# A change to a kernel

A Trainium2 kernel in raw Bass. Each change is traced through the code before it is run; then its result is given, and at the end why.

## The inputs

From the reference program:

~~~python
D_MODEL = 1024
BATCH = 1
SEQ = 512
DEPTH = 1
HEAD_DIM = 64
N_HEADS = D_MODEL // HEAD_DIM
N_HEADS_A = N_HEADS // 2
N_HEADS_B = N_HEADS - N_HEADS_A
DILATED_CONFIGS = ((128, 1), (512, 4), (2048, 16))
BLOCK = 128
KV_RANK = D_MODEL // 8
IDX_HEADS = 8
IDX_DIM = 64
IDX_SCALE = (IDX_HEADS * IDX_DIM) ** -0.5
TOPK_MAX = 256
D_FF = -(-8 * D_MODEL // (3 * 256)) * 256
EPS = 1e-6
SPLITS = (N_HEADS_A * HEAD_DIM, N_HEADS_A * HEAD_DIM, N_HEADS_A * HEAD_DIM,
          N_HEADS_B * HEAD_DIM, KV_RANK,
          IDX_HEADS * IDX_DIM, IDX_DIM, IDX_HEADS)
D_IN = sum(SPLITS)
D_MIX = 2 * D_MODEL
D_CONV = D_MIX // 2
D_LRU = D_MIX - D_CONV
CONV_GROUPS = 8
LRU_HEADS = 8
LRU_HEAD_DIM = D_LRU // LRU_HEADS
CONV_KERNEL = 31
SHORT_CONV = 4
LRU_C = 8.0
D_IN_2 = 3 * D_CONV + 2 * D_LRU
_drawn_inputs = setup_inputs
def setup_inputs(seed=0):
    out = dict(first_inputs(seed))
    for name, value in second_inputs(seed + 1).items():
        if name != "x":
            out[name + "_2"] = value
    return out
def setup_inputs(seed=0):
    import zlib
    import numpy as np
    out = dict(_drawn_inputs(seed))
    spreads = {}
    factors = {'b_ada': 3.321,
     'g_attn': 3.475,
     'kv_norm_g': 8.0,
     'g_ffn': 8.0,
     'dw_b_2': 6.475,
     'cln_g_2': 3.789,
     'cln_b_2': 8.0,
     'pw2_b_2': 7.011,
     'br_2': 46.048,
     'bi_2': 8.0}
    for name, (base, spread) in spreads.items():
        noise = np.random.default_rng([zlib.crc32(name.encode()), seed]).standard_normal(out[name].shape)
        drawn = base * np.exp(spread * noise) if base else spread * noise
        out[name] = __import__('jax').numpy.asarray(drawn.astype(out[name].dtype))
    for name, factor in factors.items():
        out[name] = (out[name] * factor).astype(out[name].dtype)
    return out
~~~

## The kernel

This version passes the check below. Parts that the changes do not touch are left out, as marked.

~~~python
from contextlib import ExitStack
import concourse.bass as bass
from concourse import mybir
F32 = mybir.dt.float32
F32R = mybir.dt.float32r
ALU = mybir.AluOpType
ACT = mybir.ActivationFunctionType
P = 128
T = 512
TT = T // P
D = 1024
KD = D // P
D_FF = 2816
KF = D_FF // P
# ... lines 15 to 19 left out
NCOL = 256
CONV = 31
SHORT = 4
PADV, PADL = CONV - 1, SHORT - 1
QSCALE = -(HD ** -0.5)
IDX_SCALE = (8 * 64) ** -0.5
W_IN_COLS = [2304, 2048, 2560, 1536, 1792, 0, 256, 512, 768, 1024, 1280]
N_IN = len(W_IN_COLS)
C_OUT = N_IN
C_GU = C_OUT + 4
C_DOWN = C_GU + 2 * (D_FF // NCOL)
C_IN2 = C_DOWN + 12
# ... lines 32 to 36 left out
ADA_FIRST, ADA_ATT, ADA_OUT, ADA_LOOP, ADA_DOWN = 8, 16, 20, 24, 35
# ... lines 38 to 42 left out
ADA_LATE = [ADA_DOWN] + list(range(ADA_OUT, ADA_LOOP))
# ... lines 44 to 71 left out
ADA_ORD = {c: n for n, c in enumerate(list(range(ADA_FIRST, ADA_OUT)) + list(range(ADA_LOOP, ADA_DOWN)) + ADA_LATE)}
ADA_DVE = ADA_ORD[ADA_LOOP]
ADA_ACC = [o % 4 if o < ADA_ORD[ADA_ATT] else o % 2 for o in range(ADA_DVE)]
ADA_ITEMS = KD
# ... lines 76 to 78 left out
GATE_BANK = (4, 5)
MEAN_AFTER, VAR_AFTER = 1, 3
MEAN_BANK = 6
def square_bank(k):
# ... lines 83 to 89 stand in the diff
        ("final_g_2", 8), ("cln_g_2", 8), ("cln_b_2", 8), ("pw2_b_2", 8), ("sc_b_2", 8), ("dw_b_2", 8),
        ("br_2", 8), ("bi_2", 8), ("lam_2", 8), ("sc_w_2", 32), ("pad", 48), ("dw_w_2", 248)]
VROW = {}
# ... lines 93 to 98 left out
def build(nc, a, out):
    with ExitStack() as ctx:
# ... lines 101 to 110 left out
        def sem(name):
            return ctx.enter_context(nc.semaphore(name))
        xT, _ = fixed("xT", [P, KD, T])
        act_hi, at_hi = fixed("act_hi", [P, KD, T], F32R)
        act_lo, at_lo = fixed("act_lo", [P, KD, T], F32R)
# ... lines 116 to 118 left out
        tmp = [fixed(f"tmp{b}", [P, T])[0] for b in range(4)]
        rstd, _ = fixed("rstd", [P, T])
        ident, _ = fixed("ident_sb", [P, P])
        ones, _ = fixed("ones", [P, P])
        vcol, _ = fixed("vcol", [P, 512])
        mod, _ = fixed("mod", [P, 72])
        scale1, _ = fixed("scale1", [P, 4, KD])
        c_sb, _ = fixed("c_sb", [P, 2, KD])
        c_act, _ = fixed("c_act", [P, 2, KD])
        eps, _ = fixed("eps", [P, 2])
# ... lines 129 to 132 left out
        cols, _ = fixed("norm_columns", [P, 8, TT], at=at_negmax)
# ... lines 134 to 136 left out
        nothing, _ = fixed("nothing", [P, 8], at=at_expinv)
# ... lines 138 to 201 left out
        psum = ctx.enter_context(nc.psum_tensor("bank", [P, 8, 512], F32))
        bank = [psum[:, b, :] for b in range(8)]
# ... lines 204 to 206 left out
        def modc(j):
            return mod[:, j:j + 1]
        SH1, SC1, GA1, SH2, SC2, GA2, SH3, SC3, GA3 = (KD * j for j in range(9))
# ... lines 210 to 218 left out
        s_lo = sem("w_lo_ready")
        s_wused = sem("w_used")
# ... lines 221 to 226 left out
        s_late_ada = [sem(f"late_ada_loaded{b}") for b in range(len(ADA_LATE))]
# ... lines 228 to 245 left out
        s_gsqused = sem("gained_squares_added")
        s_col = sem("column_sums_ready")
        s_diag = sem("diagonal_ready")
# ... lines 249 to 254 stand in the diff
        s_csum = sem("conv_added_up")
        s_sd = sem("deviation_ready")
        s_u = sem("scaled_ready")
        s_ahi = sem("act_hi_ready")
        s_alo = sem("act_lo_ready")
# ... lines 260 to 291 left out
        s_guacc = sem("gu_acc_ready")
# ... lines 293 to 295 left out
        s_fflo = sem("ff_lo_ready")
        s_x1 = sem("first_block_done")
        s_xf = sem("x_normed")
        s_i2acc = sem("in2_acc_ready")
# ... lines 300 to 344 left out
        def _(sp):
# ... lines 346 to 354 left out
            def ada_dma(c):
# ... lines 356 to 364 left out
                src = w.rearrange("(p t) c -> p t c", t=KD)[:, :, j * NCOL:(j + 1) * NCOL]
# ... lines 366 to 371 left out
            def w_in_dma(n):
                c0 = W_IN_COLS[n]
# ... lines 374 to 448 left out
            for s in range(2 * TT):
                half, t = divmod(s, TT)
                cols = slice(half * D // 2, (half + 1) * D // 2)
# ... lines 452 to 528 left out
        def _(pe):
            def chunk_ready(n):
                pe.wait_ge(s_lo, n + 1)
            def normed_parts(j, k):
                pe.wait_ge(s_alo, KD * j + k + 1)
            def tile(dst, b, cols, n_k, rhs_hi, rhs_lo, first=True, last=True, wait=None, halfway=None):
# ... lines 535 to 544 left out
            def abreast(tiles, j, ks=range(KD)):
                for k in ks:
                    normed_parts(j, k)
                    for dst, b, cols, ready in tiles:
                        wh, wl = w_hi[b][:, k, cols], w_lo[b][:, k, cols]
                        pe.matmul(dst, wh, act_hi[:, k, :], start=(k == 0), stop=False)
                        pe.matmul(dst, wh, act_lo[:, k, :], start=False, stop=False)
                        mm = pe.matmul(dst, wl, act_hi[:, k, :], start=False, stop=(k == KD - 1))
                        if k == KD - 1:
                            mm.then_inc(ready, 1)
            def tile_tokens(dst, b, cols, t, wait=None):
                ts = slice(t * P, (t + 1) * P)
                for k in range(KD):
                    if wait:
                        wait(k)
                    ah, al = act_hi[:, k, ts], act_lo[:, k, ts]
                    pe.matmul(dst, ah, w_hi[b][:, k, cols], start=(k == 0), stop=False)
                    pe.matmul(dst, ah, w_lo[b][:, k, cols], start=False, stop=False)
                    mm = pe.matmul(dst, al, w_hi[b][:, k, cols], start=False, stop=(k == KD - 1))
                return mm
            norms = [0]
# ... lines 566 to 585 stand in the diff
                for m in range(2):
                    for s in range(2):
                        mm = pe.matmul(bank[7][:, 2 * c + m:2 * c + m + 1],
                                       ada_acc[ADA_ACC[o]][:, s, m * P:(m + 1) * P], ones[:, 0:1], start=(s == 0), stop=(s == 1))
                mm.then_inc(s_adamm, 1)
            def late_products(b):
                c = ADA_LATE[b]
                pe.wait_ge(s_adaacc, ADA_ORD[c] + 1)
                for m in range(2):
                    q = 2 * (c - ADA_OUT) + m
                    for s in range(2):
                        mm = pe.matmul(bank[5][:, q:q + 1], late_acc(b)[:, s, m * P:(m + 1) * P], ones[:, 0:1],
# ... lines 598 to 681 left out
            for n in range(N_IN):
# ... lines 683 to 687 left out
                if n == 0:
                    chunk_ready(1)
                    dst = [acc_bank()[:] for _ in range(4)]
# ... lines 691 to 699 left out
                elif n >= 9:
                    for tp in range(2):
                        dst = acc_bank()
# ... lines 703 to 799 left out
            def first_out(k):
# ... lines 801 to 803 left out
                b, cols = C_OUT % 2, slice(0, P)
# ... lines 805 to 829 left out
            for t in range(1, KD):
                n = C_OUT + t // 2
                if t % 2 == 0:
                    pe.wait_ge(s_lo, n + 1)
                if t >= 4:
                    pe.wait_ge(s_res, t - 3)
                tile(bank[(t + 2) % 4][:], n % 2, slice((t % 2) * P, (t % 2 + 1) * P), KD, hi, lo).then_inc((s_racc, s_wused)[t % 2], 1)
                while ada_at[0] < ADA_OUT and ADA_ITEMS * (ada_at[0] - ADA_ATT + 1) <= ADA_TILE * t:
# ... lines 838 to 841 left out
            def gu_modulations(j):
                pe.wait_ge(s_adaacc, j + (ADA_DVE + 1))
                for m in range(2):
                    mm = pe.matmul(bank[5][:, bass.ds(j * 2 + (2 * (ADA_LOOP - ADA_OUT) + m), 1)],
                                   ada2_acc[:, m * P:(m + 1) * P], ones[:, 0:1], start=True, stop=True)
# ... lines 847 to 854 stand in the diff
                for q in range(2):
                    b = (C_GU + q) % 2
                    pe.wait_ge(s_lo, j * 2 + (C_GU + q + 1))
                    for m in range(2):
                        pe.wait_ge((s_silu, s_up)[q], j * 2 + (1 + m))
                        tile(bank[2 * q + m][:], b, slice(m * P, (m + 1) * P), KD, hi, lo).then_inc((s_guacc, s_wused)[m], 1)
                gu_modulations(j)
            pe.wait_ge(s_silu, 2 + KF)
            pe.wait_ge(s_up, 2 + KF)
            pe.wait_ge(s_fflo, 2 + KF)
            for m2 in range(KD // 2):
                for g, (k0, kn) in enumerate(((0, 8), (8, 8), (16, 6))):
                    n = C_DOWN + 3 * m2 + g
                    pe.wait_ge(s_lo, n + 1)
                    for m in range(2):
# ... lines 870 to 875 left out
                        if m == 1:
                            mm.then_inc(s_wused, 1)
                        elif g == 2:
                            mm.then_inc(s_racc, 1)
                if m2 == 0:
                    for b in range(len(ADA_LATE)):
                        late_products(b)
# ... lines 883 to 890 stand in the diff
                    b = (C_IN2 + q) % 2
                    pe.wait_ge(s_lo, j * 2 + (C_IN2 + q + 1))
                    for m in range(2):
                        pe.wait_ge((s_sig, s_v)[q], j * 2 + (1 + m))
                        tile(bank[2 * q + m][:], b, slice(m * P, (m + 1) * P), KD, hi, lo).then_inc((s_i2acc, s_wused)[m], 1)
            pe.wait_ge(s_lruw, 32)
            def gate_products(k):
                pe.wait_ge(s_xs, 2 * SHORT * (k // 2 + 1))
                for g in range(2):
                    if k:
                        pe.wait_ge((s_r, s_i)[g], k)
                    pe.matmul(bank[GATE_BANK[g]][:], (wr, wi)[g][:, k, :], tmp[k % 2][:],
                              start=True, stop=True).then_inc(s_gmm, 1)
            for slot in range(KD, C_LRU - C_IN2):
                n = C_IN2 + slot
                pe.wait_ge(s_lo, n + 1)
                for m in range(2):
                    t = 2 * (slot - KD) + m
# ... lines 909 to 912 left out
                    tile(bank[t % 4][:], n % 2, slice(m * P, (m + 1) * P), KD, hi, lo).then_inc((s_i2acc, s_wused)[m], 1)
# ... lines 914 to 916 left out
            def residual_tile(n0, t, rhs_hi, rhs_lo, free, ready):
                n = n0 + t // 2
                if t % 2 == 0:
                    pe.wait_ge(s_lo, n + 1)
                free(t)
                tile(bank[t % 4][:], n % 2, slice((t % 2) * P, (t % 2 + 1) * P), KD, rhs_hi, rhs_lo,
                     wait=ready if t == 0 else None).then_inc((s_racc, s_wused)[t % 2], 1)
# ... lines 924 to 938 left out
            with pe.Fori(0, 2) as j:
                for q in range(2):
                    b = (C_PW2 + q) % 2
                    pe.wait_ge(s_lo, j * 2 + (C_PW2 + q + 1))
                    for m in range(2):
                        pe.wait_ge(s_res, 3 * KD - 3 + 2 * q + m)
                        pe.wait_ge(s_yc, j * 4 + (2 * q + m + 1))
                        tile(bank[2 * q + m][:], b, slice(m * P, (m + 1) * P), KD,
                             lambda k: ln_hi[:, k, :], lambda k: ln_lo[:, k, :],
                             wait=(lambda k: pe.wait_ge(s_lnlo, k + 1)) if (q, m) == (0, 0) else None).then_inc((s_pacc, s_wused)[m], 1)
# ... lines 949 to 965 left out
        def _(act):
            def hi_part(n, b, half):
                act.wait_ge(s_stage[b], half * 16 + 16)
                if not isinstance(n, int) or n >= 2:
                    act.wait_ge(s_wused, n - 1)
# ... lines 971 to 975 left out
            nc.scalar.activation(nothing[:, 4:5], eps[:, 0:1], ACT.Sqrt)
# ... lines 977 to 979 left out
            for t in range(0, TT, 2):
                act.wait_ge(s_x[t], 16)
                nc.scalar.activation(x_sq[:, t, :], x_nat[:, t, :], ACT.Square, accum_out=cols[:, 7, t:t + 1]).then_inc(s_xsq, 1)
            act.wait_ge(s_xsq, TT // 2)
            act.wait_ge(s_xsqo, TT // 2)
            nc.scalar.activation(cols[:, 0, :], cols[:, 7, :], ACT.Sqrt, bias=eps[:, 0:1], scale=1.0 / D).then_inc(s_sd, 1)
            for k in range(0, KD, 2):
# ... lines 987 to 993 stand in the diff
                for k in range(KD):
                    ready(k)
                    if gains:
                        if 2 <= k < KD - 1:
                            act.wait_ge(s_gsqused, k - 1)
                        dst = tmp[2] if k == 0 else tmp[3] if k == KD - 1 else bank[6]
                        nc.scalar.activation(dst[:], xT[:, k, :], ACT.Square, scale=gains2[:, 1, k:k + 1]).then_inc(s_gsq, 1)
                    if 3 <= k < KD - 1:
                        act.wait_ge(s_sqused, (KD - 2) * (j - 1) + k - 2)
                    dst = rstd if k == 0 else tmp[1] if k == KD - 1 else bank[square_bank(k)]
# ... lines 1004 to 1024 stand in the diff
            for j in range(len(ADA_PAIRS)):
                for o in (2 * j, 2 * j + 1):
                    act.wait_ge(s_adadir, o + 1)
# ... lines 1028 to 1031 left out
                for k in (2 * j, 2 * j + 1):
                    act.wait_ge(s_u, k + 1)
                    nc.scalar.activation(act_hi[:, k, :], tmp[k % 2][:], ACT.Identity, bias=modc(SH1 + k)).then_inc(s_ahi, 1)
            tiles = [0]
            firsts = [0]
            def arrived(n, last):
                if last:
                    act.wait_ge(s_wused, n + 1)
# ... lines 1040 to 1042 left out
            def take(n, last, dst, src, scale=1.0):
# ... lines 1044 to 1057 left out
            for n in range(N_IN):
                if n == 0:
                    act.wait_ge(s_stage[0], 32)
                    act.wait_ge(s_wused, 1)
# ... lines 1062 to 1112 left out
            def exponentials(s, n):
# ... lines 1114 to 1116 left out
                nc.scalar.activation(probs[s % 4][:, 0:n], tmp[s % 2][:, 0:n], ACT.Exp, bias=negmax[:, s:s + 1],
                                     scale=-1.0, accum_out=expsum[:, s:s + 1]).then_inc(s_exp, 1)
# ... lines 1119 to 1133 left out
            for tick in range(N_U + 10):
# ... lines 1135 to 1141 left out
                if 0 <= tick - 4 < N_A and UNITS[tick - 4][2] == TT - 1:
                    g = UNITS[tick - 4][1]
                    act.wait_ge(s_pv, through(tick - 4))
                    nc.scalar.activation(act_hi[:, g, :], bank[A_OUT[g % 2]][:], ACT.Copy).then_inc(s_mhi, 1)
# ... lines 1146 to 1151 left out
                if N_A <= tick - 9 < N_U and UNITS[tick - 9][2] == TT - 1:
# ... lines 1153 to 1155 left out
                    nc.scalar.activation(act_hi[half, 4 + h // 2, :], bank[3][half, :], ACT.Copy).then_inc(s_mhi, 1)
            def after(n):
                if n + 2 < C_END:
                    hi_part(n + 2, n % 2, (n + 2) // 2)
            def out_tile(k):
                if k % 2 and k < KD - 1:
                    after(C_OUT + k // 2)
                act.wait_ge(s_res, k + 1)
# ... lines 1164 to 1170 stand in the diff
                for q in range(2):
                    for m in range(2):
                        if q == 0:
                            act.wait_ge((s_guacc, s_wused)[m], j * 2 + (1, C_GU + 1)[m])
                            act.wait_ge(s_up, j * 2 + (1 + m))
                            nc.scalar.activation(tmp[m][:], bank[m][:], ACT.Silu).then_inc(s_silu, 1)
                    hi_part(j * 2 + (C_GU + q + 2), (C_GU + q) % 2, j + (C_GU + q + 2) // 2)
# ... lines 1178 to 1180 left out
            nc.scalar.activation(lam_t[:, 1, :], lam_t[:, 0, :], ACT.Exp, scale=-1.0).then_inc(s_lama, 1)
# ... lines 1182 to 1184 left out
            def down_tile(k):
                for g in ((2,) if k % 2 else (0, 1)):
                    if k < KD - 1:
                        after(C_DOWN + 3 * (k // 2) + g)
                act.wait_ge(s_res, KD + k + 1)
# ... lines 1190 to 1198 stand in the diff
                for q in range(2):
                    if q == 0:
                        for m in range(2):
                            act.wait_ge((s_i2acc, s_wused)[m], j * 2 + (1, C_IN2 + 1)[m])
                            act.wait_ge(s_v, j * 2 + (1 + m))
                            nc.scalar.activation(tmp[m][:], bank[m][:], ACT.Sigmoid).then_inc(s_sig, 1)
                    hi_part(j * 2 + (C_IN2 + q + 2), (C_IN2 + q) % 2, j + (C_IN2 + q + 2) // 2)
            def lru_gates(p):
                for k in (2 * p, 2 * p + 1):
# ... lines 1208 to 1211 left out
                    nc.scalar.activation(decay[m][:], bank[GATE_BANK[0]][:], ACT.Sigmoid, bias=col("br_2", k)).then_inc(s_r, 1)
                    act.wait_ge(s_gmm, 2 * k + 2)
                    nc.scalar.activation(tmp[2 + m][:], bank[GATE_BANK[1]][:], ACT.Sigmoid, bias=col("bi_2", k)).then_inc(s_i, 1)
                for k in (2 * p, 2 * p + 1):
                    act.wait_ge(s_r, k + 1)
                    nc.scalar.activation(l_pad[:, k, 0:T], decay[k % 2][:], ACT.Tanh, scale=lam_t[:, 5, k:k + 1]).then_inc(s_th, 1)
                for k in (2 * p, 2 * p + 1):
                    act.wait_ge(s_th, k + 1)
                    nc.scalar.activation(decay[k % 2][:], decay[k % 2][:], ACT.Exp, scale=lam_t[:, 4, k:k + 1]).then_inc(s_a, 1)
# ... lines 1221 to 1225 left out
            def lru_mult(p):
                for k in (2 * p, 2 * p + 1):
                    act.wait_ge(s_m, k + 1)
                    nc.scalar.activation(l_pad[:, k, 0:T], l_pad[:, k, 0:T], ACT.Sqrt).then_inc(s_mt, 1)
# ... lines 1230 to 1234 left out
            for slot in range(KD, C_LRU - C_IN2):
                n = C_IN2 + slot
                dst, func, lead = ((l_pad, ACT.Copy, PADL), (lgate, ACT.Silu, 0), (cgate, ACT.Silu, 0))[(slot - KD) // 4]
                for m in range(2):
                    act.wait_ge(*((s_wused, n + 1) if m else (s_i2acc, slot + 1)))
# ... lines 1240 to 1281 left out
        def _(dve):
# ... lines 1283 to 1299 left out
            steps = [0]
            def ada_step(c, t):
# ... lines 1302 to 1310 left out
                src, w = (ada_stage[c] if late is None else late_stage[late])[:, t, :], c_act[:, 0 if c < ADA1 else 1, t:t + 1]
# ... lines 1312 to 1318 left out
                else:
                    dve.wait_ge(s_adastep, steps[0] - 1)
                    i = V.scalar_tensor_tensor(part if t < KD - 2 else acc[:, t % 2, :], src, w, part, ALU.mult, ALU.add)
                i.then_inc(s_adaacc if t == KD - 1 else s_adastep, 1)
                steps[0] += t < KD - 1
            dve.wait_ge(s_cact, 1)
            norms = [0]
            def add_squares(k, gained=False):
# ... lines 1327 to 1329 left out
                if gained:
# ... lines 1331 to 1333 left out
                    V.tensor_tensor(tmp[2][:], bank[6][:], tmp[2][:], ALU.add).then_inc(s_gsqused, 1)
# ... lines 1335 to 1337 left out
                V.tensor_tensor(rstd[:], bank[square_bank(k)][:], rstd[:], ALU.add).then_inc(s_sqused, 1)
            sds, links = [0], [0]
            def link(i):
                links[0] += 1
                i.then_inc(s_colstep, 1)
                dve.wait_ge(s_colstep, links[0])
# ... lines 1344 to 1367 stand in the diff
            link(V.reciprocal(cols[:, 1, :], cols[:, 0, :]))
            dve.wait_ge(s_ident, 16)
            diagonal(rstd, 1, s_diag)
            for k in range(1, KD, 2):
                dve.wait_ge(s_xt, k + 1)
                V.tensor_copy(xT[:, k, :], bank[X_BANK[k]][:]).then_inc(s_xTo, 1)
            dve.wait_ge(s_hi, 2)
            dve.wait_ge(s_lo, 1)
            V.tensor_tensor(w_lo[1][:], w_stage[1][:], w_hi[1][:].bitcast(F32), ALU.subtract).then_inc(s_lo, 1)
            nm = [0]
            def fold(gain, sc, slot):
                nm[0] += 1
                V.scalar_tensor_tensor(scale1[:, slot, :], mod[:, sc:sc + KD], 1.0,
                                       vcol[:, VROW[gain]:VROW[gain] + KD], ALU.add, ALU.mult).then_inc(s_mod, 1)
            halves = lambda t, j: t[:, 0:2 * KD].rearrange("p (s k) -> p s k", s=2)[:, :, 2 * j:2 * j + 2]
            dve.wait_ge(s_spread, 1)
# ... lines 1384 to 1386 left out
            for j in range(len(ADA_PAIRS)):
# ... lines 1388 to 1394 left out
                for k in (2 * j, 2 * j + 1):
                    if k >= 2:
                        dve.wait_ge(s_alo, k - 1)
                    V.scalar_tensor_tensor(tmp[k % 2][:], xT[:, k, :], scale1[:, 0, k:k + 1], bank[4][:],
                                           ALU.mult, ALU.mult).then_inc(s_u, 1)
                for k in (2 * j, 2 * j + 1):
                    dve.wait_ge(s_ahi, k + 1)
                    V.scalar_tensor_tensor(act_lo[:, k, :], tmp[k % 2][:], modc(SH1 + k),
                                           act_hi[:, k, :].bitcast(F32), ALU.add, ALU.subtract).then_inc(s_alo, 1)
# ... lines 1404 to 1406 left out
            V.tensor_tensor(w_lo[0][:, :, P:NCOL], w_stage[0][:, :, P:NCOL], w_hi[0][:, :, P:NCOL].bitcast(F32),
                            ALU.subtract).then_inc(s_lo, 1)
            nm[0] += 1
            V.memset(nothing[:, 5:6], 0.0).then_inc(s_mod, 2)
            ada_done = [0]
            def ada_more(count, chunks):
                for _ in range(count):
                    c, t = divmod(ada_done[0], ADA_ITEMS)
                    if c < len(chunks):
                        ada_step(chunks[c], t)
                        ada_done[0] += 1
            def score_sum(p, m):
                i, g = PAIRS[p]
                h, n, s = 2 * g + m, P * (i + 1), 2 * p + m
                src, w = bank[logit_banks(p)[m]][:, 0:n], wi_sb[:, i, h:h + 1]
# ... lines 1422 to 1493 left out
            def normalise(v):
# ... lines 1495 to 1497 left out
                V.reciprocal(expinv[:, s0:s1], expsum[:, s0:s1]).then_inc(s_inv, 1)
# ... lines 1499 to 1503 left out
            def low_pair(g):
                dve.wait_ge(s_mhi, g + 1)
                V.tensor_tensor(act_lo[:, g, :], bank[A_OUT[g % 2]][:], act_hi[:, g, :].bitcast(F32), ALU.subtract).then_inc(s_mlo, 1)
            def low(h):
                half, k = slice(HD * (h % 2), HD * (h % 2) + HD), 4 + h // 2
                dve.wait_ge(s_mhi, NH // 2 + h + 1)
                V.tensor_tensor(act_lo[half, k, :], bank[3][half, :], act_hi[half, k, :].bitcast(F32), ALU.subtract).then_inc(s_mlo, 1)
            for tick in range(N_U + 10):
# ... lines 1512 to 1517 left out
                if N_A <= tick - 9 < N_U and UNITS[tick - 9][2] == TT - 1:
                    low(UNITS[tick - 9][1])
            dve.wait_ge(s_mod, 3)
            added = [0]
            def residual(n0, gain, groups=1, gained=False, turn=0, between=0, chunks=()):
                r0 = added[0]
                added[0] += KD
                for k in range(KD + 1):
                    ada_more(between, chunks)
                    if k < KD:
                        dve.wait_ge(*((s_wused, n0 + groups * (k // 2 + 1)) if k % 2 else (s_racc, (r0 + k) // 2 + 1)))
                        V.scalar_tensor_tensor(xT[:, k, :], bank[(k + turn) % 4][:], gain(k), xT[:, k, :], ALU.mult, ALU.add).then_inc(s_res, 1)
                    if k >= 1:
                        add_squares(k - 1, gained)
            def residual_2(n0, r0, t):
                dve.wait_ge(*((s_wused, n0 + t // 2 + 1) if t % 2 else (s_racc, (r0 + t) // 2 + 1)))
                V.scalar_tensor_tensor(xT[:, t, :], bank[t % 4][:], scale1[:, 3, t:t + 1], xT[:, t, :],
                                       ALU.mult, ALU.add).then_inc(s_res, 1)
            ada_done[0] = 0
            residual(C_OUT, lambda k: modc(GA1 + k), turn=2, between=ADA_TILE, chunks=list(range(ADA_ATT, ADA_OUT)))
            dve.wait_ge(s_adamm, ADA_DVE)
            ms = slice(2 * ADA_ATT, 2 * ADA_OUT)
# ... lines 1540 to 1549 stand in the diff
            with dve.Fori(0, KF // 2) as j:
                dve.wait_ge(s_adaloop, j * 16 + 16)
                dve.wait_ge(s_adamm, j + ADA_DVE)
                for t in range(KD):
                    src, w = ada2_stage[:, t, :], c_act[:, 1, t:t + 1]
                    if t == 0:
                        V.tensor_scalar(bank[4][:, 0:NCOL], src, w, None, ALU.mult).then_inc(s_adastep, 1)
                    else:
                        dve.wait_ge(s_adastep, j * (KD - 1) + (ada_steps + t))
                        V.scalar_tensor_tensor(ada2_acc[:] if t == KD - 1 else bank[4][:, 0:NCOL], src, w, bank[4][:, 0:NCOL],
                                               ALU.mult, ALU.add).then_inc(s_adaacc if t == KD - 1 else s_adastep, 1)
                for m in range(2):
                    dve.wait_ge(s_silu, j * 2 + (3 + m))
                    dve.wait_ge((s_guacc, s_wused)[m], j * 2 + (2, C_GU + 2)[m])
                    dve.wait_ge(s_fflo, j * 2 + (1 + m))
                    V.tensor_tensor(tmp[2 + m][:], bank[2 + m][:], tmp[m][:], ALU.mult).then_inc(s_up, 1)
                for m in range(2):
                    dve.wait_ge(s_up, j * 2 + (3 + m))
                    V.tensor_copy(ff_hi[:, bass.ds(j * 2 + m, 1), :], tmp[2 + m][:].rearrange("p (o t) -> p o t", o=1)).then_inc(s_ffhi, 1)
                for m in range(2):
                    dve.wait_ge(s_ffhi, j * 2 + (1 + m))
                    V.tensor_tensor(ff_lo[:, bass.ds(j * 2 + m, 1), :], tmp[2 + m][:].rearrange("p (o t) -> p o t", o=1),
                                    ff_hi[:, bass.ds(j * 2 + m, 1), :].bitcast(F32), ALU.subtract).then_inc(s_fflo, 1)
            dve.wait_ge(s_adamm, ADA_DVE + KF // 2)
            ms = slice(2 * ADA_LOOP, 2 * ADA_DOWN)
# ... lines 1575 to 1584 stand in the diff
            L = lambda r: lam_t[:, r, :]
            ls = [0]
            def lam_link(i):
                ls[0] += 1
# ... lines 1589 to 1594 left out
            lam_link(V.reciprocal(L(6), L(0)))
# ... lines 1596 to 1598 left out
            lam_link(V.tensor_tensor(L(5), L(5), L(1), ALU.mult))
            lam_link(V.tensor_tensor(L(6), L(6), L(5), ALU.add))
            lam_link(V.tensor_scalar(L(7), lam, -1.0, 0.0, ALU.mult, ALU.max))
            lam_link(V.tensor_tensor(L(6), L(6), L(7), ALU.add))
# ... lines 1603 to 1608 stand in the diff
            for m0, m1 in ((2 * ADA_OUT, 2 * ADA_LOOP), (2 * ADA_DOWN, 72)):
                V.tensor_tensor(mod[:, m0:m1], bank[5][:, m0 - 2 * ADA_OUT:m1 - 2 * ADA_OUT], vcol[:, m0:m1], ALU.add).then_inc(s_mod, 1)
            dve.wait_ge(s_mod, 10)
# ... lines 1612 to 1623 stand in the diff
            V.memset(v_pad[:, :, 0:PADV], 0.0).then_inc(s_v, 1)
            V.memset(l_pad[:, :, 0:PADL], 0.0).then_inc(s_v, 1)
            taps = [(k, tap) for p in range(KD // 2) for tap in range(CONV) for k in (2 * p, 2 * p + 1)]
            taps_done = [0]
            def convolve(count):
                for _ in range(min(count, len(taps) - taps_done[0])):
                    k, tap = taps[taps_done[0]]
                    src, w = v_pad[:, k, tap:tap + T], col("dw_w_2", 8 * tap + k)
# ... lines 1632 to 1634 left out
                    if tap == 0:
                        dve.wait_ge(s_v, 2 + k + 1)
                        V.tensor_scalar(acc, src, w, col("dw_b_2", k), ALU.mult, ALU.add).then_inc(s_conv, 1)
                    else:
                        V.scalar_tensor_tensor(conv[:, k, :] if tap == CONV - 1 else acc, src, w, acc,
                                               ALU.mult, ALU.add).then_inc(s_conv, 1)
                    taps_done[0] += 1
            for k in range(KD):
                dve.wait_ge(s_sig, 2 + k + 1)
                dve.wait_ge(*((s_wused, C_IN2 + k + 1) if k % 2 else (s_i2acc, k + 2)))
                V.tensor_tensor(v_pad[:, k, PADV:PADV + T], bank[2 + k % 2][:], tmp[k % 2][:], ALU.mult).then_inc(s_v, 1)
# ... lines 1646 to 1648 left out
            def short_conv(p):
                for tap in range(SHORT):
                    for k in (2 * p, 2 * p + 1):
                        src = l_pad[:, k, tap:tap + T]
# ... lines 1653 to 1666 left out
            for p in range(KD // 2):
                ks = (2 * p, 2 * p + 1)
                convolve(TAPS_A[p])
                for k in ks:
                    dve.wait_ge(s_i, k + 1)
                    dve.wait_ge(s_xs, 2 * SHORT * (p + 1))
                    V.tensor_tensor(tmp[2 + k % 2][:], tmp[2 + k % 2][:], tmp[k % 2][:], ALU.mult).then_inc(s_gx, 1)
# ... lines 1674 to 1679 left out
                for k in ks:
                    dve.wait_ge(s_mt, k + 1)
                    dve.wait_ge(s_gx, k + 1)
                    V.tensor_tensor(tmp[2 + k % 2][:], tmp[2 + k % 2][:], l_pad[:, k, 0:T], ALU.mult).then_inc(s_bx, 1)
                for k in ks:
                    dve.wait_ge(s_bx, k + 1)
                    V.tensor_tensor_scan(hidden[k % 2][:], decay[k % 2][:], tmp[2 + k % 2][:], 0.0, ALU.mult, ALU.add).then_inc(s_scan, 1)
# ... lines 1687 to 1689 left out
            for k in range(1, KD):
                if k >= 2:
                    dve.wait_ge(s_csum, k - 1)
                V.tensor_tensor(tmp[3][:], (conv[:, 0, :] if k == 1 else tmp[3][:]), conv[:, k, :], ALU.add).then_inc(s_csum, 1)
# ... lines 1694 to 1699 left out
                if k >= 1:
                    add_squares(k - 1)
            add_squares(KD - 1)
# ... lines 1703 to 1709 stand in the diff
                    if k >= 2:
                        dve.wait_ge(s_lns, k - 1)
                    V.scalar_tensor_tensor(tmp[k % 2][:], conv[:, k, :], col("cln_g_2", k), bank[4][:], ALU.mult, ALU.mult).then_inc(s_lnu, 1)
                if k >= 1:
                    dve.wait_ge(s_lns, k)
                    V.tensor_copy(ln_hi[:, k - 1, :], tmp[2 + (k - 1) % 2][:]).then_inc(s_lnhi, 1)
                    dve.wait_ge(s_lnhi, k)
                    V.tensor_tensor(ln_lo[:, k - 1, :], tmp[2 + (k - 1) % 2][:], ln_hi[:, k - 1, :].bitcast(F32), ALU.subtract).then_inc(s_lnlo, 1)
# ... lines 1718 to 1723 left out
            for k in range(KD):
                dve.wait_ge(*((s_wused, C_PW2 + k // 2 + 1) if k % 2 else (s_pacc, k // 2 + 1)))
                if k >= 2:
                    dve.wait_ge(s_yclo, k - 1)
                V.scalar_tensor_tensor(tmp[k % 2][:], bank[k % 4][:], col("pw2_b_2", k), cgate[:, k, :], ALU.add, ALU.mult).then_inc(s_yc, 1)
                dve.wait_ge(s_yc, 4 + k + 1)
                V.tensor_copy(act_hi[:, k, :], tmp[k % 2][:]).then_inc(s_ychi, 1)
                dve.wait_ge(s_ychi, k + 1)
                V.tensor_tensor(act_lo[:, k, :], tmp[k % 2][:], act_hi[:, k, :].bitcast(F32), ALU.subtract).then_inc(s_yclo, 1)
            for t in range(KD + 1):
                if t < KD:
# ... lines 1735 to 1742 stand in the diff
NCONST = 4
CKV_STEPS = 2 * TT + 1
TOP_STEPS = 3 + (TOPK // 8) * 6 + 6
# ... lines 1746 to 1751 left out
_OUT = (1, T, D)
# ... lines 1753 to 1789 left out
~~~

## The check

Each version is built for the chip and then run in the instruction-level simulator with its race detector on. The run must end, and the outputs must be finite and agree with the reference within bounds. A version can fail by a data race, a semaphore race, a deadlock, NaN or inf, wrong values, a read of memory that it has not written, or a refusal by the build. The simulator fills memory that was never written with NaN and refuses most reads of bytes that still belong to an earlier tile.

## Change 1, to the kernel above

~~~diff
--- before.py
+++ after.py
@@ -83,7 +83,7 @@
     return 4 + k % 2
 LN_CHUNKS = (3,)
 RES_AT = (3, 5, 7)
-WARM = 4
+WARM_COLUMNS, WARM_SPREAD = 2, 6
 TAPS_V, TAPS_LX, TAPS_BEFORE = 31, 16, 26
 TAPS_A, TAPS_B = (10, 10, 10, 10), (10, 10, 10, 18)
 VECS = [("b_ada", 48), ("mod_b_2", 24), ("g_attn", 8), ("g_ffn", 8), ("g_final", 8), ("norm_g_2", 8),
@@ -249,6 +249,7 @@
         s_spread = sem("rstd_spread")
         s_gcol = sem("gained_sums_ready")
         s_sdg = sem("gained_deviation_ready")
+        s_rc = sem("inverse_columns_ready")
         s_g2 = sem("gains_squared")
         s_gains = sem("shifted_gains_ready")
         s_colstep = sem("column_step")
@@ -566,20 +567,38 @@
             def keep_warm(count, b):
                 for _ in range(count):
                     pe.matmul(bank[b][:, 0:P], ones[:], ones[:], start=True, stop=True)
+            spreads = [0]
             def square_sums(gained=False, idle=3):
                 norms[0] += 1
                 j = norms[0]
+                def sums(b, src, opens, closes):
+                    for t in range(TT):
+                        mm = pe.matmul(bank[b][:, t:t + 1], src[:, t * P:(t + 1) * P], ones[:, 0:1],
+                                       start=(opens and t == 0), stop=closes, skip_group_check=True)
+                    return mm
+                plain = 0 if gained else 6
                 if gained:
                     pe.wait_ge(s_gsqused, KD - 2)
-                    pe.matmul(bank[5][:], ones[:], tmp[2][:], start=True, stop=False)
+                    sums(7, tmp[2], True, False)
                 pe.wait_ge(s_sqused, (KD - 2) * j)
-                pe.matmul(bank[4][:], ones[:], rstd[:], start=True, stop=False)
+                sums(plain, rstd, True, False)
                 if gained:
                     pe.wait_ge(s_gsq, KD)
-                    pe.matmul(bank[5][:], ones[:], tmp[3][:], start=False, stop=True).then_inc(s_gcol, 1)
+                    sums(7, tmp[3], False, True).then_inc(s_gcol, 1)
                 pe.wait_ge(s_sq, KD * j)
-                pe.matmul(bank[4][:], ones[:], tmp[1][:], start=False, stop=True).then_inc(s_col, 1)
-                keep_warm(WARM, idle)
+                sums(plain, tmp[1], False, True).then_inc(s_col, 1)
+                keep_warm(WARM_COLUMNS, idle)
+                if gained:
+                    spread(6, 7)
+                spread(4, 5)
+                keep_warm(WARM_SPREAD, idle)
+            def spread(b, c):
+                spreads[0] += 1
+                pe.wait_ge(s_rc, spreads[0])
+                for t in range(TT):
+                    mm = pe.matmul(bank[b][:, t * P:(t + 1) * P], cols[:, c, t:t + 1].to_broadcast([P, P]), ident[:],
+                                   start=True, stop=True)
+                mm.then_inc(s_spread, 1)
             def ada_products(c):
                 o = ADA_ORD[c]
                 pe.wait_ge(s_adaacc, o + 1)
@@ -847,8 +866,12 @@
                 mm.then_inc(s_adamm, 1)
             b0, b1 = C_GU % 2, (C_GU + 1) % 2
             low, high = slice(0, P), slice(P, 2 * P)
+            pe.wait_ge(s_lo, C_GU + 1)
+            two, third = [(bank[0][:], b0, low, s_guacc), (bank[1][:], b0, high, s_wused)], [(bank[2][:], b1, low, s_guacc)]
+            abreast(two, 1, range(KD // 2))
             pe.wait_ge(s_lo, C_GU + 2)
-            abreast([(bank[0][:], b0, low, s_guacc), (bank[1][:], b0, high, s_wused), (bank[2][:], b1, low, s_guacc)], 1)
+            abreast(third, 1, range(KD // 2))
+            abreast(two + third, 1, range(KD // 2, KD))
             tile(bank[3][:], b1, high, KD, hi, lo).then_inc(s_wused, 1)
             gu_modulations(0)
             with pe.Fori(1, KF // 2) as j:
@@ -883,8 +906,13 @@
             square_sums(gained=True)
             pe.wait_ge(s_res, 2 * KD)
             b0, b1 = C_IN2 % 2, (C_IN2 + 1) % 2
+            pe.wait_ge(s_lo, C_IN2 + 1)
+            two, third = [(bank[0][:], b0, low, s_i2acc), (bank[1][:], b0, high, s_wused)], [(bank[2][:], b1, low, s_i2acc)]
+            abreast(two, 2, range(KD // 2))
+            pe.wait_ge(s_alo, 3 * KD)
             pe.wait_ge(s_lo, C_IN2 + 2)
-            abreast([(bank[0][:], b0, low, s_i2acc), (bank[1][:], b0, high, s_wused), (bank[2][:], b1, low, s_i2acc)], 2)
+            abreast(third, 2, range(KD // 2))
+            abreast(two + third, 2, range(KD // 2, KD))
             tile(bank[3][:], b1, high, KD, hi, lo).then_inc(s_wused, 1)
             with pe.Fori(1, KD // 2) as j:
                 for q in range(2):
@@ -987,7 +1015,7 @@
                 act.wait_ge(s_xt, k + 1)
                 nc.scalar.activation(xT[:, k, :], bank[X_BANK[k]][:], ACT.Copy).then_inc(s_xTr, 1)
             norms = [0]
-            def squares(ready, src=None, gains=False, between=None, behind=None):
+            def squares(ready, src=None, gains=False, between=None):
                 norms[0] += 1
                 j = norms[0]
                 nc.scalar.activation(nothing[:, 4:5], eps[:, 0:1], ACT.Sqrt)
@@ -1004,21 +1032,18 @@
                     nc.scalar.activation(dst[:], (src or xT)[:, k, :], ACT.Square).then_inc(s_sq, 1)
                 if gains:
                     act.wait_ge(s_gcol, 1)
-                    nc.scalar.activation(bank[6][:], bank[5][:], ACT.Sqrt, bias=eps[:, 1:2], scale=1.0 / D).then_inc(s_sdg, 1)
-                if behind:
-                    behind()
+                    nc.scalar.activation(cols[:, 6, :], bank[7][:, 0:TT], ACT.Sqrt, bias=eps[:, 1:2], scale=1.0 / D).then_inc(s_sdg, 1)
                 if between:
                     between()
                 act.wait_ge(s_col, j)
-                d = bank[7 if gains else 5]
-                nc.scalar.activation(d[:], bank[4][:], ACT.Sqrt, bias=eps[:, 0:1], scale=1.0 / D).then_inc(s_sd, 1)
+                nc.scalar.activation(cols[:, 4, :], bank[0 if gains else 6][:, 0:TT], ACT.Sqrt, bias=eps[:, 0:1], scale=1.0 / D).then_inc(s_sd, 1)
             splits = [0]
-            def act_hi_parts(shift):
+            def act_hi_parts(shift, banks):
                 j = splits[0]
                 splits[0] += 1
                 for k in range(KD):
                     act.wait_ge(s_u, KD * j + k + 1)
-                    nc.scalar.activation(act_hi[:, k, :], tmp[k % 2][:], ACT.Identity, bias=modc(shift + k)).then_inc(s_ahi, 1)
+                    nc.scalar.activation(act_hi[:, k, :], bank[banks[k % 2]][:], ACT.Identity, bias=modc(shift + k)).then_inc(s_ahi, 1)
             hi_part(0, 0, 0)
             hi_part(1, 1, 0)
             splits[0] += 1
@@ -1164,7 +1189,7 @@
             squares(out_tile)
             after(C_OUT + 3)
             act.wait_ge(s_mod, 3)
-            act_hi_parts(SH2)
+            act_hi_parts(SH2, (5, 7))
             act.wait_ge(s_alo, 2 * KD)
             nc.scalar.activation(nothing[:, 4:5], eps[:, 0:1], ACT.Silu).then_inc(s_silu, 2)
             with act.Fori(0, KF // 2) as j:
@@ -1190,9 +1215,10 @@
             act.wait_ge(s_g2, 1)
             nc.scalar.activation(gains2[:, 1, :], gains2[:, 0, :], ACT.Sqrt, bias=eps[:, 0:1]).then_inc(s_gains, 1)
             act.wait_ge(s_gains, 1)
-            squares(down_tile, gains=True, behind=lambda: after(C_DOWN + 11))
+            squares(down_tile, gains=True)
+            after(C_DOWN + 11)
             act.wait_ge(s_mod, 6)
-            act_hi_parts(SH3)
+            act_hi_parts(SH3, (5, 2))
             nc.scalar.activation(nothing[:, 4:5], eps[:, 0:1], ACT.Sigmoid).then_inc(s_sig, 2)
             act.wait_ge(s_alo, 3 * KD)
             with act.Fori(0, KD // 2) as j:
@@ -1344,24 +1370,24 @@
             def diagonal(dst, c, ready):
                 for t in range(TT):
                     V.tensor_scalar(dst[:, t * P:(t + 1) * P], ident[:], cols[:, c, t:t + 1], None, ALU.mult).then_inc(ready, 1)
-            def inverse(dst, src):
+            def inverse():
                 norms[0] += 1
                 sds[0] += 1
                 dve.wait_ge(s_sd, sds[0])
-                link(V.reciprocal(dst[:], src[:]))
+                V.reciprocal(cols[:, 5, :], cols[:, 4, :]).then_inc(s_rc, 1)
             splits = [0]
-            def normed(slot, shift, rstd):
+            def normed(slot, shift, rstd, banks):
                 j = splits[0]
                 splits[0] += 1
                 for k in range(KD + 1):
                     if k < KD:
                         if k >= 2:
                             dve.wait_ge(s_alo, KD * j + k - 1)
-                        V.scalar_tensor_tensor(tmp[k % 2][:], xT[:, k, :], scale1[:, slot, k:k + 1], rstd[:],
+                        V.scalar_tensor_tensor(bank[banks[k % 2]][:], xT[:, k, :], scale1[:, slot, k:k + 1], rstd[:],
                                                ALU.mult, ALU.mult).then_inc(s_u, 1)
                     if k >= 1:
                         dve.wait_ge(s_ahi, KD * j + k)
-                        V.scalar_tensor_tensor(act_lo[:, k - 1, :], tmp[(k - 1) % 2][:], modc(shift + k - 1),
+                        V.scalar_tensor_tensor(act_lo[:, k - 1, :], bank[banks[(k - 1) % 2]][:], modc(shift + k - 1),
                                                act_hi[:, k - 1, :].bitcast(F32), ALU.add, ALU.subtract).then_inc(s_alo, 1)
             sds[0] += 1
             dve.wait_ge(s_sd, sds[0])
@@ -1540,10 +1566,11 @@
             V.tensor_tensor(mod[:, ms], bank[7][:, ms], vcol[:, ms], ALU.add).then_inc(s_mod, 1)
             dve.wait_ge(s_mod, 4)
             fold("g_ffn", SC2, 1)
-            inverse(bank[4], bank[5])
+            inverse()
             dve.wait_ge(s_res, KD)
             dve.wait_ge(s_mod, 5)
-            normed(1, SH2, bank[4])
+            dve.wait_ge(s_spread, 2)
+            normed(1, SH2, bank[4], (5, 7))
             ada_steps = steps[0]
             dve.memset(nothing[:, 1:2], 0.0).then_inc(s_up, 2)
             dve.memset(nothing[:, 3:4], 0.0).then_inc(s_fflo, 2)
@@ -1575,10 +1602,6 @@
             V.tensor_tensor(mod[:, ms], bank[5][:, 2 * (ADA_LOOP - ADA_OUT):2 * (ADA_DOWN - ADA_OUT)], vcol[:, ms], ALU.add).then_inc(s_mod, 1)
             dve.wait_ge(s_mod, 6)
             fold("norm_g_2", SC3, 2)
-            steps[0] += KF // 2 * (KD - 1)
-            dve.wait_ge(s_fflo, 2 + KF)
-            ada_done[0] = 0
-            ada_more(ADA_ITEMS * len(ADA_LATE), ADA_LATE)
             g = vcol[:, VROW["g_final"]:VROW["g_final"] + KD]
             V.tensor_tensor(gains2[:, 0, :], g, g, ALU.mult).then_inc(s_g2, 1)
             lam = vcol[:, VROW["lam_2"]:VROW["lam_2"] + KD]
@@ -1603,6 +1626,10 @@
             lam_link(V.tensor_scalar(L(5), L(6), 8.0, None, ALU.mult))
             lam_link(V.tensor_scalar(L(4), L(6), -8.0, None, ALU.mult))
             assert ls[0] == LAM_STEPS
+            steps[0] += KF // 2 * (KD - 1)
+            dve.wait_ge(s_fflo, 2 + KF)
+            ada_done[0] = 0
+            ada_more(ADA_ITEMS * len(ADA_LATE), ADA_LATE)
             dve.wait_ge(s_mod, 7)
             V.tensor_tensor(scale1[:, 0, :], scale1[:, 2, :], vcol[:, VROW["g_final"]:VROW["g_final"] + KD], ALU.mult).then_inc(s_mod, 1)
             dve.wait_ge(s_adamm, len(ADA_ORD))
@@ -1612,12 +1639,13 @@
             V.tensor_scalar(scale1[:, 3, :], mod[:, GA3:GA3 + KD], 1.0, None, ALU.add).then_inc(s_mod, 1)
             residual(C_DOWN, lambda k: modc(GA2 + k), 3, gained=True)
             dve.wait_ge(s_sdg, 1)
-            link(V.reciprocal(bank[5][:], bank[6][:]))
+            V.reciprocal(cols[:, 7, :], cols[:, 6, :]).then_inc(s_rc, 1)
+            inverse()
             dve.wait_ge(s_res, 2 * KD)
             dve.wait_ge(s_mod, 11)
-            dve.wait_ge(s_col, 2)
-            normed(0, SH3, bank[5])
-            inverse(bank[4], bank[7])
+            dve.wait_ge(s_spread, 3)
+            normed(0, SH3, bank[6], (5, 2))
+            dve.wait_ge(s_spread, 4)
             dve.wait_ge(s_u, 3 * KD)
             for k in range(KD):
                 V.scalar_tensor_tensor(xT[:, k, :], xT[:, k, :], col("g_final", k), bank[4][:], ALU.mult, ALU.mult).then_inc(s_x1, 1)
@@ -1703,7 +1731,8 @@
             for t in range(MEAN_AFTER + 1, VAR_AFTER + 1):
                 residual_2(C_LRU, 2 * KD, t)
             dve.wait_ge(s_cen, KD)
-            inverse(bank[4], bank[5])
+            inverse()
+            dve.wait_ge(s_spread, 5)
             t = VAR_AFTER + 1
             for k in range(KD + 1):
                 if k < KD:
@@ -1735,8 +1764,9 @@
                     residual_2(C_OUT2, 3 * KD, t)
                 if t >= 1:
                     add_squares(t - 1)
-            inverse(bank[4], bank[5])
+            inverse()
             dve.wait_ge(s_res, 4 * KD)
+            dve.wait_ge(s_spread, 6)
             for k in range(KD):
                 V.scalar_tensor_tensor(xT[:, k, :], xT[:, k, :], col("final_g_2", k), bank[4][:], ALU.mult, ALU.mult).then_inc(s_xf, 1)
 VROWS = (128, 80, 128, 120)
~~~

### Trace

1. Hunks in order.
 - Constants: `WARM = 4` becomes `WARM_COLUMNS, WARM_SPREAD = 2, 6`, which are bank numbers for `keep_warm`.
 - New semaphore `s_rc`.
 - PE `square_sums`: the all-ones products into banks 4 and 5 become column sums into bank 6 (plain), or bank 0 (plain) and bank 7 (gained). New `spread(b, c)` waits `s_rc`, writes bank b and increments `s_spread`.
 - PE gu and in2 starts: `abreast` is split into `two` and `third`, with an added `s_alo` wait of 3 * KD in in2.
 - ACT `squares`: Sqrt of 4 columns into `cols` 4 and 6; `behind` is dropped. `act_hi_parts` reads banks (5, 7) or (5, 2).
 - ACT: `after(C_DOWN + 11)` is moved behind `squares`.
 - DVE `inverse`: reciprocal of `cols` 4 into `cols` 5. `normed` stages in two PSUM banks.
 - DVE first norm: `inverse()` and a wait for `s_spread` 2.
 - DVE: late ada steps are moved behind the lam links.
 - DVE second norm: reciprocal into `cols` 7, `inverse()`, waits for `s_spread` 3 and 4, and `normed(0, SH3, bank[6], (5, 2))`.
 - DVE LN and final norms: waits for `s_spread` 5 and 6.

2. Column sums. `sums(b, src, opens, closes)` sets `start` only at t = 0 of the opening call. The Trainium skill's PSUM page says a first matmul clears the bits of the whole bank over the quadrants written, and a later matmul without the flag overwrites where the bit is clear and adds where it is set. Columns 1 to 3 of the first call therefore overwrite, and all four columns of the second call add. Each column is one bank's [P, 1] output, so the values come out right.

3. Spread values. The stationary is `cols[:, c, t:t + 1].to_broadcast([P, P])` and the moving operand is `ident`. Output [m, n] is the sum over p of cols[p] * ident[p, n] = cols[n] in every partition m. That is the per-token factor across partitions, the layout `normed` needs. Four t blocks fill 512 columns, one bank.

4. Semaphore counts. The initial norm leaves `s_spread` at 1, as `dve.wait_ge(s_spread, 1)` shows. Norm after out: `s_rc` 1, `s_spread` 2. Gained call: `spread(6, 7)` waits `s_rc` 2, giving `s_spread` 3; `spread(4, 5)` waits `s_rc` 3, giving 4. LN gives 5 and final gives 6. The DVE waits 2, 3, 4, 5, 6 match. In the gained case DVE issues the `cols` 7 reciprocal first and `inverse()` second, the order in which PE spreads. Both increments come from one in-order engine, and PE's second matmul group cannot overtake.

5. Does the norm after out collide in its banks? The plain sums go to bank 6. ACT reads `bank[6][:, 0:TT]` once `s_col` arrives, then increments `s_sd`; DVE waits it and increments `s_rc`; PE waits that in `spread(4, 5)`. Then `keep_warm(6)` writes bank 6 after ACT's read. The earlier `keep_warm(2)` touches bank 2, whose residual readers are k = 0 and k = 4 (turn 2); `s_sq` at KD implies those residual steps finished. Clean here.

6. Staging banks (5, 7) in that norm. Bank 5 held squares of odd k; their adds precede `s_col` through `s_sqused`. Bank 7 held ada products, and DVE itself read `bank[7][:, ms]` before, linked through `s_mod` 4. In `normed`, write k waits `s_alo` k - 1, so the buffer of k - 2 has been read by ACT (through `s_ahi`) and by DVE. For k = 2 the wait is 9, for k = 7 it is 14. PE's new `third` writes bank 2, not a staging bank. `gu_modulations(0)` writes bank 5 only after `s_adaacc`, produced in DVE's later loop. Closed.

7. Each staging `scalar_tensor_tensor` in that norm reads SBUF `xT` and PSUM `bank[4]` and writes fp32 to PSUM: one PSUM tensor input, so the limit on VectorE holds. The `act_lo` form has one PSUM and one SBUF tensor. Legal.

8. Gained norm, inputs. Bank 6 carries gained squares for k = 1 to 6, and DVE adds them into `tmp[2]`, reaching `s_gsqused` 6 before PE's first sum. Bank 7 takes the gained sums and bank 0 the plain ones. Bank 0's last residual reader is k = 4, complete before `s_sqused` reaches its count. ACT reads bank 7 after `s_gcol` and bank 0 after `s_col`. PE's `two` writes bank 0 only behind `spread(4, 5)`, which waits `s_rc` 3, set after ACT's Sqrt. That reuse is ordered.

9. Staging banks (5, 2) here. `keep_warm(2)` comes before `spread(6, 7)` on PE, and matmuls complete in order, so `s_spread` 3 covers it before DVE writes bank 2. `third` writes bank 2 behind `pe.wait_ge(s_alo, 3 * KD)` = 24, the last staged read. Closed by that line.

10. What does PE do after the two spreads of the gained call? The tail is `spread(6, 7)`, `spread(4, 5)`, `keep_warm(WARM_SPREAD, idle)`. `WARM_SPREAD` is 6 and the call is `square_sums(gained=True)`, so idle is its default 3. Three matmuls run `pe.matmul(bank[6][:, 0:P], ones[:], ones[:], start=True, stop=True)`, writing into columns 0 to 127 of bank 6.

11. Who uses bank 6 at that time? `dve.wait_ge(s_spread, 3)` releases `normed(0, SH3, bank[6], (5, 2))`, which takes bank 6 as the rstd operand for k = 0 to 7. `s_spread` 3 is incremented by the spread itself, before the warm matmuls.

12. Is there a wait that holds the warm matmuls until `normed` ends? Before them PE waits only `s_rc` 3, and `inverse()` issues that reciprocal before `normed`. The first `s_alo` wait for split 2 is in `abreast(two, 2, ...)`, after `square_sums` returns. DVE does not wait for `s_spread` 4 until `normed` has been issued. So the three PE writes and the eight DVE reads of bank 6, all four quadrants, are unordered in both directions. The skill's PSUM page says such TensorE-write and VectorE-read overlap on one bank and quadrant is a collision.

13. Timing does not save it: after `s_rc` 3 PE needs four short matmuls and three warm ones, while DVE must still do eight 512-column steps paced by ACT. Beyond the race, tokens 0 to 127 would read a constant from `ones` in place of the gained factor.

14. Remaining places. The late ada move stays before the reads of `s_mod` 7 and `s_adamm`; `steps[0]` moves with it. In LN and final, the warm write to bank 6 follows ACT's read as in step 5; the intervening tile schedule of those calls is left out.

15. The first certain fault is the unordered bank 6 pair in the gained norm: the warm-up writes against `normed`'s reads. Wrong values would follow, but the race detector should report the access pair earlier. The forecast is a data race.

Verdict before the run: it fails with a data race (chance of passing: 4 in 100).

### Result

The version passed the check.

## Why change 1 passed

A near version failed with a data race:

~~~text
PsumBankConflict: PSUM bank conflict (core 0): Activation READ(bank) and the earlier PE WRITE(bank) both use PSUM bank 7, partitions 0-31, and nothing orders them: the earlier instruction is PE instruction #3079 and engine Activation is only synchronized with PE instructions through #3075.
Prior Instruction I-3412 :  PE Matmult out=[dt.float32@bank_set+3587:[[4096, 128], [1, 1]]] in=[dt.float32@ones_64_set:[[128, 128], [1, 1]], dt.float32@tmp1_59_set+384:[[512, 128], [1, 128]]] start_tensor_calc=False stop_tensor_calc=True tile_size=(128, 128) tile_position=(0, 0)  update:S[column_sums_ready]++1
[cut]
~~~

From that version to this one:

~~~diff
--- before.py
+++ after.py
@@ -572,20 +572,20 @@
                 norms[0] += 1
                 j = norms[0]
-                b = bank[7 if gained else 6]
-                def sums(c0, src, opens, closes):
+                def sums(b, src, opens, closes):
                     for t in range(TT):
-                        mm = pe.matmul(b[:, c0 + t:c0 + t + 1], src[:, t * P:(t + 1) * P], ones[:, 0:1],
+                        mm = pe.matmul(bank[b][:, t:t + 1], src[:, t * P:(t + 1) * P], ones[:, 0:1],
                                        start=(opens and t == 0), stop=closes, skip_group_check=True)
                     return mm
+                plain = 0 if gained else 6
                 if gained:
                     pe.wait_ge(s_gsqused, KD - 2)
-                    sums(TT, tmp[2], True, False)
+                    sums(7, tmp[2], True, False)
                 pe.wait_ge(s_sqused, (KD - 2) * j)
-                sums(0, rstd, not gained, False)
+                sums(plain, rstd, True, False)
                 if gained:
                     pe.wait_ge(s_gsq, KD)
-                    sums(TT, tmp[3], False, True).then_inc(s_gcol, 1)
+                    sums(7, tmp[3], False, True).then_inc(s_gcol, 1)
                 pe.wait_ge(s_sq, KD * j)
-                sums(0, tmp[1], False, True).then_inc(s_col, 1)
+                sums(plain, tmp[1], False, True).then_inc(s_col, 1)
                 keep_warm(WARM_COLUMNS, idle)
                 if gained:
@@ -1033,9 +1033,9 @@
                 if gains:
                     act.wait_ge(s_gcol, 1)
-                    nc.scalar.activation(cols[:, 6, :], bank[7][:, TT:2 * TT], ACT.Sqrt, bias=eps[:, 1:2], scale=1.0 / D).then_inc(s_sdg, 1)
+                    nc.scalar.activation(cols[:, 6, :], bank[7][:, 0:TT], ACT.Sqrt, bias=eps[:, 1:2], scale=1.0 / D).then_inc(s_sdg, 1)
                 if between:
                     between()
                 act.wait_ge(s_col, j)
-                nc.scalar.activation(cols[:, 4, :], bank[7 if gains else 6][:, 0:TT], ACT.Sqrt, bias=eps[:, 0:1], scale=1.0 / D).then_inc(s_sd, 1)
+                nc.scalar.activation(cols[:, 4, :], bank[0 if gains else 6][:, 0:TT], ACT.Sqrt, bias=eps[:, 0:1], scale=1.0 / D).then_inc(s_sd, 1)
             splits = [0]
             def act_hi_parts(shift, banks):
~~~

The weakest spot is the gained call of `square_sums`. ACT is released by `s_gcol` and reads `bank[7][:, 0:TT]` while PE may still be running the plain sums of `tmp[1]`. The line that keeps this right is `plain = 0 if gained else 6`: those sums go to bank 0, which ACT reads only after `act.wait_ge(s_col, j)`.

In the near version both column groups sat in bank 7, at `c0` 0 and `TT`. Its message names a PE write at `bank_set+3587`, which is 7 × 512 + 3: bank 7, column 3, the last of the four `tmp1` matmuls. ACT was synchronized through #3075 and the write is #3079, four PE instructions later, as `TT` sums give. Columns 0 to 3 and 4 to 7 are disjoint, yet the message counts the bank. The Trainium skill's PSUM page states the same rule: keep two engines apart by bank and quadrant, not by address.

The warm matmuls are harmless. `def keep_warm(count, b)` takes the count first, so with `idle=3` they write bank 3. In the gained call, its last residual read, k = 7, precedes them through `s_res`, the square of that k, and `pe.wait_ge(s_sq, KD * j)`.

On a chip. No chip run of this version is shown, and a pass in the simulator leaves that open.

The trace in hindsight. Step 10 went wrong. It took `keep_warm(WARM_SPREAD, idle)` as three matmuls into bank 6, assuming the argument order. The printed `def keep_warm(count, b)` with `for _ in range(count)` and `bank[b]` gives six matmuls into bank 3; the removed `keep_warm(WARM, idle)`, with `WARM = 4`, used the same order.

The facts of step 11 hold, but steps 12, 13 and 15 draw their false conclusions from that misreading. Nothing writes bank 6 between `spread(6, 7)` and the reads of `normed`, so neither the race nor the wrong values of step 13 exist in this version.

The error begins in step 1, which calls 2 and 6 bank numbers: they are counts. Steps 5, 9 and 14 repeat it. In the gained call `keep_warm(WARM_COLUMNS, idle)` is two matmuls into bank 3, not three into bank 2; in the other calls the bank is their `idle`, and those calls are not printed.

Step 8 quoted the right waits, `s_gcol` for bank 7 and `s_col` for bank 0, but did not ask what PE writes between the two increments. That is the place where the near version failed.

To carry over. Before charging a helper's call with a bank conflict, bind its arguments to the printed parameter list. When a partial result is released early to another engine, check that the PE matmuls still to come write a different PSUM bank or quadrant, or are held by a wait until that engine has read, since disjoint columns of one bank are not enough.
